# A change to a kernel

A Trainium2 kernel in raw Bass. Each change is traced through the code before it is run; then its result is given, and at the end why.

## The inputs

From the reference program:

~~~python
D_MODEL = 2048
BATCH = 1
SEQ = 256
DEPTH = 1
DEC_BATCH = 8
DEC_SEQ = 8
PAST_LEN = 256
PAGE_SIZE = 128
F32 = jnp.float32
N_META = 16
RMS_EPS = 1e-6
M_H = 4
M_DK = 128
M_DV = 256
M_CHUNK = 64
F_BIAS_INIT = 3.0
A_H = 8
A_DH = 128
IDX_H = 16
IDX_D = 64
TOPK_MAX = 256
Q_BLOCK = 128
REL_BUCKETS = 32
REL_MAX_DIST = 128
PEER_H = 8
PEER_DQ = 256
N_KEYS = 128
N_EXPERTS = N_KEYS * N_KEYS
PEER_TOPK = 16
PEER_BLOCK = 128
IN_SPLITS = (M_H * M_DK, M_H * M_DK, M_H * M_DV, M_H * M_DV, M_H, M_H,
             A_H * A_DH, A_H * A_DH, A_H * A_DH, IDX_H * IDX_D, IDX_D, IDX_H)
P_IN = sum(IN_SPLITS)
MIX = M_H * M_DV + A_H * A_DH
kernel_name = 'mlstm_dsa_peer_hybrid_step'
_drawn_inputs = setup_inputs
def setup_inputs(seed: int = 0) -> dict:
    key = jax.random.key(seed)
    ks = jax.random.split(key, 24)
    n_pages = PAST_LEN // PAGE_SIZE
    n_used = DEC_BATCH * n_pages
    n_pool = n_used + max(1, n_used // 4)
    def nrm(k, shape, s):
        return jax.random.normal(k, shape, F32) * s
    page_table = jax.random.permutation(ks[8], n_pool)[:n_used].reshape(DEC_BATCH, n_pages).astype(jnp.int32)
    return {
        'x_prompt': nrm(ks[0], (BATCH, SEQ, D_MODEL), 1.0),
        'x_sample': nrm(ks[1], (DEC_BATCH, DEC_SEQ, D_MODEL), 1.0),
        'cache_k': nrm(ks[2], (DEPTH, n_pool, PAGE_SIZE, A_H, A_DH), 1.0),
        'cache_v': nrm(ks[3], (DEPTH, n_pool, PAGE_SIZE, A_H, A_DH), 1.0),
        'cache_kidx': nrm(ks[4], (DEPTH, n_pool, PAGE_SIZE, IDX_D), 1.0),
        'state_C': nrm(ks[5], (DEPTH, DEC_BATCH, M_H, M_DK, M_DV), 0.1),
        'state_n': nrm(ks[6], (DEPTH, DEC_BATCH, M_H, M_DK), 0.1),
        'state_m': nrm(ks[7], (DEPTH, DEC_BATCH, M_H), 1.0),
        'page_table': page_table,
        'meta_tokens': nrm(ks[9], (N_META, D_MODEL), 1.0),
        'rel_bias': nrm(ks[10], (REL_BUCKETS, A_H), 0.5),
        'final_norm_g': 1.0 + nrm(ks[11], (D_MODEL,), 0.02),
        'norm1_g': 1.0 + nrm(ks[12], (DEPTH, D_MODEL), 0.02),
        'w_in': nrm(ks[13], (DEPTH, D_MODEL, P_IN), D_MODEL ** -0.5),
        'b_i': nrm(ks[14], (DEPTH, M_H), 0.1),
        'b_f': F_BIAS_INIT + nrm(ks[15], (DEPTH, M_H), 0.1),
        'mh_norm_g': 1.0 + nrm(ks[16], (DEPTH, M_H * M_DV), 0.02),
        'w_out': nrm(ks[17], (DEPTH, MIX, D_MODEL), MIX ** -0.5),
        'norm2_g': 1.0 + nrm(ks[18], (DEPTH, D_MODEL), 0.02),
        'peer_wq': nrm(ks[19], (DEPTH, D_MODEL, PEER_H * PEER_DQ), D_MODEL ** -0.5),
        'peer_k1': nrm(ks[20], (DEPTH, PEER_H, N_KEYS, PEER_DQ // 2), (PEER_DQ // 2) ** -0.5),
        'peer_k2': nrm(ks[21], (DEPTH, PEER_H, N_KEYS, PEER_DQ // 2), (PEER_DQ // 2) ** -0.5),
        'peer_u': nrm(ks[22], (DEPTH, N_EXPERTS, D_MODEL), D_MODEL ** -0.5),
        'peer_v': nrm(ks[23], (DEPTH, N_EXPERTS, D_MODEL), PEER_H ** -0.5),
    }
def setup_inputs(seed=0):
    import zlib
    import numpy as np
    out = dict(_drawn_inputs(seed))
    spreads = {}
    factors = {'final_norm_g': 8.423, 'b_f': 8.0, 'mh_norm_g': 3.107, 'norm2_g': 3.274}
    for name, (base, spread) in spreads.items():
        noise = np.random.default_rng([zlib.crc32(name.encode()), seed]).standard_normal(out[name].shape)
        drawn = base * np.exp(spread * noise) if base else spread * noise
        out[name] = __import__('jax').numpy.asarray(drawn.astype(out[name].dtype))
    for name, factor in factors.items():
        out[name] = (out[name] * factor).astype(out[name].dtype)
    return out
~~~

## The kernel

This version passes the check below. Parts that the changes do not touch are left out, as marked.

~~~python
from contextlib import ExitStack
import numpy as np
import concourse.bass as bass
from concourse import mybir
ALU = mybir.AluOpType
ACT = mybir.ActivationFunctionType
F32 = mybir.dt.float32
I32 = mybir.dt.int32
U32 = mybir.dt.uint32
FR = mybir.dt.float32r
AX_X = mybir.AxisListType.X
P = 128
D = 2048
KC = D // P
META, SEQ, SB, ST = 16, 256, 8, 8
TP = META + SEQ
TS = SB * ST
T = TP + TS
N = SEQ + TS
MH, DK, DV = 4, 128, 256
AH, DH = 8, 128
IH, ID = 16, 64
TOPK_P = 64
PAST, PAGE = 256, 128
TOPK_S = (PAST + ST) // 4
KS = PAST + ST
NK = 128
PH, PK = 8, 16
BUCKETS = 32
EPS = 1e-6
NEG = -1.0e30
GONE = -3.0e38
C_MQ, C_MK, C_MV, C_MO = 0, 512, 1024, 2048
C_IG, C_FG = 3072, 3076
C_AQ, C_AK, C_AV, C_IQ, C_IK, C_IW = 3080, 4104, 5128, 6152, 7176, 7240
J_MQ, J_MK, J_MV, J_MO, J_AQ, J_AK, J_AV, J_IQ = 0, 4, 8, 16, 24, 32, 40, 48
NJ = 56
NAT = [(0, 128), (128, 128), (256, 16), (TP, TS)]
XTILES = [(0, 128), (128, 128), (256, 80)]
NTILES = [(0, 128), (128, 128), (256, 64)]
BTW = 400
RW = 528
NU, NV, ND = 6, 6, 8
LAG = 20
HB = 16
LD = 256
SMALL_LOADS = 11
def bucket_of(rel):
    rel = np.maximum(rel, 0)
    half = BUCKETS // 2
    nf = np.maximum(rel, 1).astype(np.float32)
    scale = np.float32(np.log(128 / half))
    large = half + (np.log(nf / np.float32(half)).astype(np.float32) / scale * np.float32(BUCKETS - half)).astype(np.int32)
    return np.where(rel < half, rel, np.minimum(large, BUCKETS - 1))
def constants():
    p = np.arange(P)
    out = {}
    out["ident"] = np.eye(P)
    out["ones"] = np.ones((P, P))
    out["iota"] = np.tile(np.arange(P), (P, 1))
    s = np.arange(TP)
    out["causal_p"] = np.stack([np.where(s[None] <= META + 128 * i + p[:, None], 0, NEG) for i in range(2)], 1).reshape(P, -1)
    t = META + np.arange(SEQ)
    out["decay_p"] = np.stack([np.where(c + p[:, None] <= t[None], 0, NEG) for c, _ in NAT[:3]], 1).reshape(P, -1)
    r = np.arange(TS)
    same = r[:, None] // ST == r[None] // ST
    out["decay_s"] = np.where(same & (r[:, None] <= r[None]), 0, NEG)
    ks = np.arange(KS)
    out["causal_s"] = np.where(ks[None] <= PAST + (r % ST)[:, None], 0, NEG)
    out["head_row"] = (np.arange(MH)[:, None, None] == np.arange(MH)[None, :, None]).repeat(P, 2).reshape(MH, -1)
    out["spread_h"] = np.arange(IH)[:, None] == (p // ST)[None]
    out["same_t"] = (p % ST)[:, None] == np.tile(np.arange(ST), SB)[None]
    ht = np.arange(AH * ST)
    out["pick_b"] = ((r // ST)[:, None, None] == np.arange(SB)[None, :, None]) & ((r % ST)[:, None, None] == (ht % ST)[None, None])
    out["pick_b"] = out["pick_b"].reshape(TS, -1)
    out["flip"] = np.eye(P)[::-1]
    out["flip_t"] = np.kron(np.eye(AH), np.eye(ST)[::-1])
    out["bucket_hot"] = np.arange(BUCKETS)[:, None] == bucket_of(271 - np.arange(RW))[None]
    at, packed, col = {}, [], 0
    for name, a in out.items():
        at[name] = (col, a.shape)
        packed.append(np.pad(a.astype(np.float32), ((0, P - a.shape[0]), (0, 0))))
        col += a.shape[1]
    return at, np.concatenate(packed, 1)
def plan_jobs():
# ... lines 86 to 117 left out
    for i in range(3):
        jobs += [("x2n", i, q) for q in range(4)]
    return {k: n for n, k in enumerate(jobs)}
def build(nc, a, o, consts, const_at):
    JOB = plan_jobs()
    ctx = ExitStack()
    base = 16512
    def at(name, offset, shape, dt=F32):
        return nc.alloc_sbuf_tensor_at(name, shape, dt, offset=base + offset, align_bytes=4)
    def sem(name):
        return ctx.enter_context(nc.semaphore(name))
    U_DR, V_DR = a["peer_u"][0], a["peer_v"][0]
    ROUNDS = [PH * PK, PH * PK, PH * PK // 2]
    FIRST = [0, PH * PK, 2 * PH * PK]
    TOTAL = sum(ROUNDS)
    COLS = [P, P, TS]
    def tail_sync(sp, out, load_weights):
        for q in range(SB):
            evacuated(sp, ("sO", q))
        load_weights(2)
        for n, name in enumerate(("peer_k1", "peer_k2")):
            sp.dma_start(knat[n][:], a[name][0].rearrange("h k d -> k h d")).then_inc(S["knat_in"], 16)
        load_weights(3)
        sp.wait_ge(S["topk_read"], 1)
        g = a["final_norm_g"]
        sp.dma_start(gf[:], bass.AP(tensor=g.tensor, offset=g.offset, ap=[[0, P], [1, D]])).then_inc(S["gf_in"], 16)
        for t, (c, w) in enumerate(NTILES):
            sp.wait_ge(S["y_done"], t + 1)
            dst = o["y_prompt"][0][c:c + w] if t < 2 else o["y_sample"].rearrange("b t d -> (b t) d")
            out(dst, ynat[t][0:w, :])
    def tail_tensor(pe, open_bank, close, flip, norm_sum, weight_loop, loop_read):
# ... lines 149 to 174 left out
        for i in range(3):
            for q in range(4):
                b = open_bank(("x2n", i, q))
                for n in range(4):
                    mm = flip(b[:, n * P:(n + 1) * P], x2[:, 4 * q + n, P * i:P * i + P], P)
                close(mm)
        banks_idle(pe, ("x2n", 2, 3))
        for t, (c, w) in enumerate(NTILES):
            acc = bank[4 * (t % 2):4 * (t % 2) + 4]
            if t == 2:
                pe.wait_ge(S["y_done"], 1)
            for d in range(4):
                for n in range(4):
                    pe.matmul(acc[d][0:w, n * P:(n + 1) * P], h1T[:, 4 * d + n, c:c + w], ident[:], start=(n == 0), stop=False, skip_group_check=True)
            for j in range(ROUNDS[t]):
                r = FIRST[t] + j
                pe.wait_ge(S["diag_done"], r + 1)
                pe.wait_ge(v_in[r % NV], 16 * (r // NV + 1))
                for d in range(4):
                    mm = pe.matmul(acc[d][0:w, :], diag[r % ND][:, 0:w], vslot[r % NV][:, 512 * d:512 * d + 512],
                                   start=False, stop=(j == ROUNDS[t] - 1), skip_group_check=True)
                mm.then_inc(S["acc_done"], 1)
    def tail_scalar(act, link, square_all, root, loop_copy):
        for q in range(4):
            b = take(act, ("k12", q))
            give(nc.scalar.copy(kT12[:, 4 * q:4 * q + 4, :], b[:].rearrange("p (n w) -> p n w", n=4)), ("k12", q))
        act.wait_ge(S["proj_lo"], 2 + 2 * 18)
        act.wait_ge(S["proj_hi"], 2 + 2 * 18)
        square_all(1, h1T, squares2, lambda c: None)
        root(("norm2",), 1, N)
        for k in range(KC):
            act.wait_ge(S["x2_done"], k + 1)
            nc.scalar.copy(x2h[:, k, :], x2[:, k, 0:N]).then_inc(S["x2h_done"], 1)
        loop_copy(3, qqT[:, :, 0:N])
        for i in range(3):
            for q in range(4):
                b = take(act, ("pS", i, q))
                give(nc.scalar.copy(sc[i][:, 4 * q:4 * q + 4, :], b[:].rearrange("p (n w) -> p n w", n=4)), ("pS", i, q))
        for i in range(3):
            for q in range(4):
                b = take(act, ("x2n", i, q))
                give(nc.scalar.copy(x2n[i][:, 512 * q:512 * q + 512], b[:]), ("x2n", i, q))
        def gate_exp(i):
            act.wait_ge(S["best_done"], i + 1)
            nc.scalar.activation(gate[i][:], gate[i][:], ACT.Exp).then_inc(S["gate_exp"], 1)
        def row_scale(t):
            acc, w = bank[4 * (t % 2):4 * (t % 2) + 4], COLS[t]
            act.wait_ge(S["acc_done"], FIRST[t] + ROUNDS[t])
            for d in range(4):
                ins = nc.scalar.activation(ynat[t][0:w, 512 * d:512 * d + 512], acc[d][0:w, :], ACT.Square, accum_out=ssq[0:w, d:d + 1])
            ins.then_inc(S["sums_sq"], 1)
            act.wait_ge(S["sums_ms"], t + 1)
            nc.scalar.activation(ssq[0:w, 0:1], ssq[0:w, 0:1], ACT.Sqrt).then_inc(S["sums_rms"], 1)
        gate_exp(0)
        for t in range(3):
            for h in range(ROUNDS[t] // HB):
                batch = FIRST[t] // HB + h
                cols = slice(HB * h, HB * h + HB)
                act.wait_ge(S["dot_done"], HB * (batch + 1))
                nc.scalar.activation(dots[t % 2][:, cols], dots[t % 2][:, cols], ACT.Gelu).then_inc(S["gelu_done"], 1)
                if t == 0 and h in (1, 4):
                    gate_exp(1 if h == 1 else 2)
                if t and h == 1:
                    row_scale(t - 1)
                act.wait_ge(S["coef_done"], batch + 1)
                for j in range(HB * h, HB * h + HB):
                    r = FIRST[t] + j
                    if r >= ND:
                        act.wait_ge(S["acc_done"], r - ND + 1)
                    src = ident if t < 2 else ident2[:]
                    nc.scalar.activation(diag[r % ND][:, 0:COLS[t]], src, ACT.Copy, scale=coef[t % 2][:, j:j + 1]).then_inc(S["diag_done"], 1)
        row_scale(2)
    def tail_pool(pool):
        evacuated(pool, ("x2n", 2, 3))
        for r in range(TOTAL + LAG):
            if r < TOTAL:
                t = 0 if r < FIRST[1] else 1 if r < FIRST[2] else 2
                if r == FIRST[t]:
                    pool.wait_ge(S["e_done"], t + 1)
                rows_ = expert2 if t == 2 else expert[t]
                if r >= NU:
                    pool.wait_ge(S["dot_done"], r - NU + 1)
                nc.gpsimd.indirect_dma_start(out=uslot[r % NU][:], out_offset=None, in_=U_DR,
                                             in_offset=bass.IndirectOffsetOnAxis(ap=rows_[:, r - FIRST[t]:r - FIRST[t] + 1], axis=0)).then_inc(u_in[r % NU], 16)
            if r >= LAG:
                v = r - LAG
                t = 0 if v < FIRST[1] else 1 if v < FIRST[2] else 2
                rows_ = expert2 if t == 2 else expert[t]
                if v >= NV:
                    pool.wait_ge(S["acc_done"], v - NV + 1)
                nc.gpsimd.indirect_dma_start(out=vslot[v % NV][:], out_offset=None, in_=V_DR,
                                             in_offset=bass.IndirectOffsetOnAxis(ap=rows_[:, v - FIRST[t]:v - FIRST[t] + 1], axis=0)).then_inc(v_in[v % NV], 16)
    def tail_vector(dve, link, mean, loop_copy):
        for q in range(SB):
            evacuated(dve, ("sO", q))
        with dve.Fori(0, 4) as i:
            for c in range(4):
                dve.wait_ge(S["proj_mm"], i * 4 + (14 * 4 + 5 + c))
                dst = xT[:, bass.ds(i * 4 + c, 1), META:T]
                nc.vector.tensor_tensor(dst, dst, bank[c][:, 0:N].rearrange("p (a n) -> p a n", a=1), ALU.add)\
                    .then_inc(S["proj_lo" if c < 2 else "proj_hi"], 1)
        dve.wait_ge(S["proj_lo"], 2 + 2 * 18)
        dve.wait_ge(S["proj_hi"], 2 + 2 * 18)
# ... lines 278 to 292 left out
        def candidates(i, k):
            if k % 4 == 0:
                evacuated(dve, ("pS", i, k // 4))
            for r in range(2):
                top = best[:, k, 8 * r:8 * r + 8]
                link(nc.vector.max(top, sc[i][:, k, :]))
                link(nc.vector.max_index(besti[:, k, 8 * r:8 * r + 8], top, sc[i][:, k, :]))
                if r == 0:
                    link(nc.vector.match_replace(sc[i][:, k, :], top, sc[i][:, k, :], GONE))
        def pair_sums(i):
            evacuated(dve, ("pS", 2, 3))
            cview = cand[:].rearrange("p h (k j) -> p h k j", k=PK)
            link(nc.vector.tensor_tensor(cview, rows4(side(best, 0)), cols4(side(best, 1)), ALU.add))
            link(nc.vector.tensor_copy(bestf[:], besti[:]))
        def best_pairs(i, h):
            for r in range(2):
                top = sums[:, h, 8 * r:8 * r + 8]
                link(nc.vector.max(top, cand[:, h, :]))
                link(nc.vector.max_index(pair[:, h, 8 * r:8 * r + 8], top, cand[:, h, :]))
                if r == 0:
                    link(nc.vector.match_replace(cand[:, h, :], top, cand[:, h, :], GONE))
        def places(i):
            nc.vector.tensor_tensor(gate[i][:], sums[:], sums[:, :, 0:1].to_broadcast([P, PH, PK]), ALU.subtract).then_inc(S["best_done"], 1)
            link(nc.vector.tensor_scalar(place[:, 0], pair[:], 4, None, ALU.logical_shift_right))
            link(nc.vector.tensor_scalar(place[:, 1], pair[:], 15, None, ALU.bitwise_and))
            link(nc.vector.tensor_copy(placef[:], place[:]))
        def key_of(n):
            link(nc.vector.tensor_tensor(equal[:], rows4(placef[:, n]), cols4(iota[:, 0:PK].rearrange("p (h k) -> p h k", h=1).to_broadcast([P, PH, PK])), ALU.is_equal))
            link(nc.vector.tensor_tensor(equal[:], equal[:], cols4(side(bestf, n)), ALU.mult))
            link(nc.vector.tensor_reduce(slot[:, n, :].rearrange("p (h k) -> p h k", h=PH), equal[:], AX_X, ALU.add))
        def gates_and_rows(i):
            link(nc.vector.scalar_tensor_tensor(expert[i][:], slot_of[i][:, 0, :], float(NK), slot_of[i][:, 1, :], ALU.mult, ALU.add))
            dve.wait_ge(S["gate_exp"], i + 1)
            link(nc.vector.tensor_reduce(gsum[:, 0:PH], gate[i][:], AX_X, ALU.add))
            link(nc.vector.reciprocal(gsum[:, PH:2 * PH], gsum[:, 0:PH]))
            ins = nc.vector.tensor_tensor(gate[i][:], gate[i][:], gsum[:, PH:2 * PH].rearrange("p (h a) -> p h a", a=1).to_broadcast([P, PH, PK]), ALU.mult)
            if i == 2:
                link(ins)
                flat = gate[2][:].rearrange("p h k -> p (h k)")
                for n in range(2):
                    half = slice(TS * n, TS * n + TS)
                    nc.vector.tensor_copy(expert2[half, :], expert[2][half, half])
                    ins = nc.vector.tensor_copy(gate2[half, :], flat[half, half])
            ins.then_inc(S["e_done"], 1)
        def topk_step(i, u):
            if u < 2 * PH:
                candidates(i, u)
            elif u == 2 * PH:
                pair_sums(i)
            elif u <= 3 * PH:
                best_pairs(i, u - 2 * PH - 1)
            elif u == 3 * PH + 1:
                places(i)
            elif u <= 3 * PH + 3:
                key_of(u - 3 * PH - 2)
        STEPS = 3 * PH + 4
        slot_of = [slot, slot, slot]
        for u in range(STEPS):
            topk_step(0, u)
        gates_and_rows(0)
        link(nc.vector.tensor_tensor(ident2[:], ident[:, 0:TS], ident[:, TS:P], ALU.add))
        def coefficients(batch):
            t = 0 if batch < FIRST[1] // HB else 1 if batch < FIRST[2] // HB else 2
            h = batch - FIRST[t] // HB
            cols = slice(HB * h, HB * h + HB)
            weight = gate[t][:].rearrange("p h k -> p (h k)") if t < 2 else gate2[:]
            dve.wait_ge(S["gelu_done"], batch + 1)
            nc.vector.tensor_tensor(coef[t % 2][:, cols], dots[t % 2][:, cols], weight[:, cols], ALU.mult).then_inc(S["coef_done"], 1)
        def row_out(t):
            acc, w = bank[4 * (t % 2):4 * (t % 2) + 4], COLS[t]
            dve.wait_ge(S["sums_sq"], t + 1)
            link(nc.vector.tensor_reduce(gsum[0:w, 0:1], ssq[0:w, 0:4], AX_X, ALU.add))
            nc.vector.tensor_scalar(ssq[0:w, 0:1], gsum[0:w, 0:1], 1.0 / D, EPS, ALU.mult, ALU.add).then_inc(S["sums_ms"], 1)
            dve.wait_ge(S["sums_rms"], t + 1)
            link(nc.vector.reciprocal(gsum[0:w, 1:2], ssq[0:w, 0:1]))
            if t == 0:
                dve.wait_ge(S["gf_in"], 16)
            for d in range(4):
                part = slice(512 * d, 512 * d + 512)
                ins = nc.vector.scalar_tensor_tensor(ynat[t][0:w, part], acc[d][0:w, :], gsum[0:w, 1:2], gf[0:w, part], ALU.mult, ALU.mult)
            ins.then_inc(S["y_done"], 1)
        for t in range(3):
            evacuated(dve, ("x2n", t, 3))
            for j in range(ROUNDS[t]):
                r = FIRST[t] + j
                dve.wait_ge(u_in[r % NU], 16 * (r // NU + 1))
                nc.vector.tensor_tensor_reduce(uslot[r % NU][:], uslot[r % NU][:], x2n[t][:], 1.0, 0.0, ALU.mult, ALU.add,
                                               dots[t % 2][:, j:j + 1]).then_inc(S["dot_done"], 1)
                if r >= HB and r % HB == 3:
                    coefficients(r // HB - 1)
                if t and j == 2 * HB + 6:
                    row_out(t - 1)
                if t == 0:
                    if 2 <= j < 2 + STEPS:
                        topk_step(1, j - 2)
                    if j == 2 + STEPS + HB:
                        gates_and_rows(1)
                    if 50 <= j < 50 + STEPS:
                        topk_step(2, j - 50)
                    if j == 50 + STEPS + HB:
                        gates_and_rows(2)
                        dve.sem_inc(S["topk_read"], 1)
        coefficients(TOTAL // HB - 1)
        row_out(2)
    with ctx:
        NC0 = 3 * P
        c0 = at("c0", 0, [P, NC0])
        ident, ones, iota = c0[:, 0:P], c0[:, P:2 * P], c0[:, 2 * P:3 * P]
        gcol = at("gcol", 1536, [P, 56])
        rnorm = at("rnorm", 5888, [P, T])
        small = 7232
        xT = at("xT", 8192, [P, KC, T])
        h1T = xT[:, :, META:T]
        PR = 29696
        CH = T * 4
        projT = at("projT", PR, [P, NJ, T])
        xnat = at("xnat", PR, [P, 3, D])
        WR = PR + NJ * CH
# ... lines 411 to 413 left out
        NR = WR + 33024 + KC * CH
# ... lines 415 to 428 left out
        CS = NR + 41024
        c1 = at("c1", CS, [P, const_at["bucket_hot"][0] - NC0])
        def const(name):
            c, shape = const_at[name]
            return c1[0:shape[0], c - NC0:c - NC0 + shape[1]]
# ... lines 434 to 462 left out
        ML = PR + J_MV * CH
# ... lines 464 to 468 left out
        AV = PR + J_AV * CH
        qz = at("qz", AV, [P, SB * (TS + ST)])
        kwz = at("kwz", AV + 2304, [TS, SB, DK])
        MX = WR + 33024
# ... lines 473 to 485 left out
        SI = PR + 16384
# ... lines 487 to 496 left out
        SW = NR + 16448
# ... lines 498 to 504 left out
        X2 = 29696
        x2h = at("x2h", X2, [P, KC, N], FR)
        x2l = at("x2l", X2 + 20480, [P, KC, N], FR)
        x2 = at("x2", X2 + 40960, [P, KC, 3 * P])
        squares2 = [at(f"squares2_{n}", X2 + 65536 + 1280 * n, [P, N]) for n in range(2)]
        qqT = at("qqT", WR + 33024, [P, KC, 3 * P])
        knat = [at(f"knat{n}", 162560 + 8192 * n, [P, PH, P]) for n in range(2)]
        kT12 = at("kT12", 178944, [P, 2 * PH, P])
        x2n = [at(f"x2n{n}", o_, [P, D]) for n, o_ in enumerate((162560, 170752, 187136))]
        sc = [at(f"sc{n}", o_, [P, 2 * PH, NK]) for n, o_ in enumerate((98304, 195328, 203520))]
        TK = 132096
        best = at("best", TK, [P, 2 * PH, PK])
        besti = at("besti", TK + 1024, [P, 2 * PH, PK], U32)
        bestf = at("bestf", TK + 2048, [P, 2 * PH, PK])
        pair = at("pair", TK + 3072, [P, PH, PK], U32)
        sums = at("sums", TK + 3584, [P, PH, PK])
        gsum = at("gsum", TK + 4096, [P, 2 * PH])
        slot = at("slot", TK + 4160, [P, 2, PH * PK])
        QD = WR + 33024
        cand = at("cand", QD, [P, PH, PK * PK])
        equal = at("equal", QD + 8192, [P, PH, PK, PK])
        place = at("place", QD + 16384, [P, 2, PH, PK], U32)
        placef = at("placef", QD + 17408, [P, 2, PH, PK])
        expert = [at(f"expert{n}", 2048 + 512 * n, [P, PH * PK], I32) for n in range(3)]
        gate = [at(f"gate{n}", 3584 + 512 * n, [P, PH, PK]) for n in range(3)]
        dots = [at(f"dots{n}", 5120 + 512 * n, [P, PH * PK]) for n in range(2)]
        coef = [at(f"coef{n}", 6144 + 512 * n, [P, PH * PK]) for n in range(2)]
        expert2 = at("expert2", small, [P, PH * PK // 2], I32)
        gate2 = at("gate2", small + 256, [P, PH * PK // 2])
        ssq = at("ssq", small + 512, [P, 4])
        ident2 = at("ident2", 137600, [P, 64])
        uslot = [at(f"uslot{n}", X2 + 8192 * n, [P, D]) for n in range(NU)]
        vslot = [at(f"vslot{n}", X2 + 8192 * (NU + n), [P, D]) for n in range(NV)]
        diag = [at(f"diag{n}", X2 + 8192 * (NU + NV) + 512 * n, [P, P]) for n in range(ND)]
        gf = at("gf", QD, [P, D])
        ynat = [at(f"ynat{n}", o_, [P, D]) for n, o_ in enumerate((195328, 203520, 178944))]
        bank = [ctx.enter_context(nc.psum_tensor(f"bank{i}", [P, 512], F32)) for i in range(8)]
        rb_dram = nc.dram_tensor("rb_dram", (AH, RW), F32).ap()
        bank_free = [sem(f"bank_free{i}") for i in range(8)]
        mm_ready = sem("mm_ready")
        S = {n: sem(n) for n in (
            "const_in", "ki_sent", "v_sent", "m_sent", "nsa_done", "attn_done", "small_in", "x_in",
            "gatew_in", "bhot_in", "bt_in", "act_step", "vec_step", "square", "square_used",
            "rnorm_sqrt", "rnorm_done", "xn_done", "xnh_done", "xnl_done", "w_hi", "w_lo", "w_in0", "w_in1",
            "proj_mm", "proj_lo", "proj_hi", "gates", "gates_ln", "rows_done", "rows_exp", "ones_set",
            "decay_done", "kw_done", "hn", "ssq", "rms", "cout_sent", "c_in0", "c_in1", "c_sent0", "c_sent1",
            "qz_zero", "kwz_done", "natk_sent0", "natk_sent1", "out_sent", "row_sent", "relu_used", "logit_done",
            "exp_done", "prob_done", "iqz_zero", "iqz_done", "kin_in0", "kin_in1", "wz_done", "keepS_done",
            "qpad_zero", "qpad_done", "k_in0", "k_in1", "v_in0", "v_in1", "logitS_done", "expS_done", "probS_done",
            "x2_done", "x2h_done", "x2l_done", "qq_dup", "knat_in", "cand_done", "best_done", "gate_exp", "e_done",
            "dot_done", "gelu_done", "coef_done", "diag_done", "acc_done", "sums_sq", "sums_ms", "sums_rms", "y_done", "gf_in", "topk_read",
        )}
        u_in = [sem(f"u_in{n}") for n in range(NU)]
        v_in = [sem(f"v_in_{n}") for n in range(NV)]
        def take(eng, key):
            eng.wait_ge(mm_ready, JOB[key] + 1)
            return bank[JOB[key] % 8]
        def give(ins, key):
            return ins.then_inc(bank_free[JOB[key] % 8], 1)
        def evacuated(eng, key):
            eng.wait_ge(bank_free[JOB[key] % 8], JOB[key] // 8 + 1)
        def banks_idle(eng, key, which=range(8)):
            for b in which:
                n = (JOB[key] - b) // 8 + 1
                if n > 0:
                    eng.wait_ge(bank_free[b], n)
# ... lines 571 to 580 left out
        def _(sp):
            def out(dst, src):
                outs_sent[0] += 1
                sp.dma_start(dst, src).then_inc(S["out_sent"], 16)
            def load_weights(n):
                w, col, iters = w_parts[n]
                with sp.Fori(0, iters) as i:
                    for s in range(2):
                        sp.wait_ge(S["proj_mm"], (i + w_first[n]) * 4 + 2 * (s + 1))
                        src = w.rearrange("(k p) n -> p k n", p=P)[:, :, bass.ds(i * (2 * LD) + (col + LD * s), LD)]
                        sp.dma_start(wring[s][:], src).then_inc(S[f"w_in{s}"], 16)
            sp.dma_start(c0[:], consts[:, 0:NC0]).then_inc(S["const_in"], 16)
            xp, xs, mt = a["x_prompt"][0], a["x_sample"].rearrange("b t d -> (b t) d"), a["meta_tokens"]
# ... lines 594 to 600 left out
            sp.dma_start(grow[48:56, :], a["mh_norm_g"][0].rearrange("(k p) -> k p", p=P)).then_inc(S["small_in"], 16)
            sp.dma_start(c1[:], consts[:, NC0:NC0 + c1.shape[1]]).then_inc(S["small_in"], 16)
            sp.dma_start(bi[:], a["b_i"].rearrange("a h -> h a")).then_inc(S["small_in"], 16)
            sp.dma_start(bf[:], a["b_f"].rearrange("a h -> h a")).then_inc(S["small_in"], 16)
# ... lines 605 to 616 left out
            sp.dma_start(bhot[:], consts[0:BUCKETS, cb:cb + RW]).then_inc(S["bhot_in"], 16)
            def rows_out(name, i, c=None):
                c0_, w_ = NAT[i]
                if i < 3:
                    dst = o[f"{name}_prompt"][0, 0]
                    dst = dst.rearrange("t h d -> t (h d)") if name != "kidx" else dst
                    dst = dst[c0_:c0_ + w_]
                else:
                    dst = o[f"{name}_sample"][0].rearrange("b t h d -> (b t) (h d)") if name != "kidx" \
                        else o[f"{name}_sample"][0].rearrange("b t d -> (b t) d")
                if c is not None:
                    dst = dst[:, c:c + 512]
                return dst
# ... lines 630 to 644 left out
            def load_C(h):
                s = h % 2
                sp.dma_start(C0[s][:, :, 0:DV], a["state_C"][0][:, h].rearrange("b k v -> k b v")).then_inc(S[f"c_in{s}"], 16)
# ... lines 648 to 670 left out
            src = bass.AP(tensor=rb_dram.tensor, offset=rb_dram.offset, ap=[[1, P], [RW, AH], [1, BTW]])
            sp.dma_start(bt_raw[:], src).then_inc(S["bt_in"], 16)
            for h in range(AH):
                src = bass.AP(tensor=rb_dram.tensor, offset=rb_dram.offset + RW * h + 8, ap=[[1, ST], [1, KS]])
                sp.dma_start(bs_raw[ST * h:ST * h + ST], src).then_inc(S["bt_in"], 16)
            page = [sp.value_load(pages[0:1, n:n + 1], min_val=0, max_val=a["cache_k"].shape[1] - 1) for n in range(2 * SB)]
            for b in range(SB):
# ... lines 678 to 685 left out
            for b in range(SB):
# ... lines 687 to 690 left out
                for g in range(2):
                    sp.dma_start(kpage[s][:, g, :], a["cache_k"][0, page[2 * b + g]].rearrange("t h d -> t (h d)")).then_inc(S[f"k_in{s}"], 16)
                    sp.dma_start(vpage[s][:, g, :], a["cache_v"][0, page[2 * b + g]].rearrange("t h d -> t (h d)")).then_inc(S[f"v_in{s}"], 16)
                sp.dma_start(vnew[s][:], av_nat[ST * b:ST * b + ST, 3, :]).then_inc(S[f"v_in{s}"], 16)
            tail_sync(sp, out, load_weights)
            sp.wait_ge(S["out_sent"], 16 * outs_sent[0])
        @block.tensor
        def _(pe):
            def open_bank(key):
                if JOB[key] >= 8:
                    pe.wait_ge(bank_free[JOB[key] % 8], JOB[key] // 8)
                return bank[JOB[key] % 8]
            def close(mm):
                mm.then_inc(mm_ready, 1)
            def flip(out_, in_, rows):
                return pe.transpose(out_, in_, ident[0:rows, 0:rows])
            def norm_sum(key, turn, width, squares_):
                b = open_bank(key)
                for c in range(KC):
                    pe.wait_ge(S["square"], KC * turn + c + 1)
                    mm = pe.matmul(b[:, 0:width], ones, squares_[c % 2][:, 0:width], start=(c == 0), stop=(c == KC - 1))
                    if c < KC - 1:
                        mm.then_inc(S["square_used"], 1)
                close(mm)
            def weight_loop(n, rhs):
                first, iters, width = w_first[n], w_parts[n][2], N if n > 1 else T
                with pe.Fori(0, iters) as i:
                    for s in range(2):
                        if n == 2:
                            pe.wait_ge(S[f"w_in{s}"], (i + (first + 1)) * 16)
                        for c in range(2):
                            dst_ = bank[2 * s + c][:, 0:width]
                            if n != 2:
                                pe.wait_ge(S["w_lo"], i * 4 + (split_from[n] + 2 * s + c + 1))
                            pe.wait_ge(S["proj_lo" if s == 0 else "proj_hi"], (i + first) * 2 + (c + 1))
                            for k in range(KC):
                                if n == 2:
# ... lines 728 to 733 left out
            def loop_read(n):
                done = 2 + 2 * (w_first[n] + w_parts[n][2])
                pe.wait_ge(S["proj_lo"], done)
                pe.wait_ge(S["proj_hi"], done)
# ... lines 738 to 901 left out
            for q in range(SB):
# ... lines 903 to 929 left out
                evacuated(pe, ("sP", q))
                pe.wait_ge(S[f"v_in{q % 2}"], 48 * (q // 2 + 1))
                for h in range(AH):
                    cols = slice(ST * h, ST * h + ST)
# ... lines 934 to 939 left out
        def _(act):
            steps = [0]
            def link(ins):
                steps[0] += 1
                ins.then_inc(S["act_step"], 1)
                act.wait_ge(S["act_step"], steps[0])
            def square_all(turn, src, squares_, ready):
                for c in range(KC):
                    ready(c)
                    if c >= 2:
                        act.wait_ge(S["square_used"], (KC - 1) * turn + c - 1)
                    nc.scalar.activation(squares_[c % 2][:, 0:src.shape[2]], src[:, c, :], ACT.Square).then_inc(S["square"], 1)
            def root(key, turn, width):
                evacuated(act, key)
                nc.scalar.activation(rnorm[:, 0:width], rnorm[:, 0:width], ACT.Sqrt).then_inc(S["rnorm_sqrt"], 1)
            def loop_copy(n, dst):
                first, iters, width = w_first[n], w_parts[n][2], dst.shape[2]
                def high(i, c):
                    if c % 2 == 0:
                        act.wait_ge(S[f"w_in{c // 2}"], (i + (first + 1)) * 16)
                    act.wait_ge(S["proj_mm"], (i + first) * 4 + (c + 3))
                    nc.scalar.copy(wh[n][c % 2][:], wring[c // 2][:, :, P * (c % 2):P * (c % 2) + P]).then_inc(S["w_hi"], 1)
# ... lines 962 to 974 left out
            def x_ready(c):
                if c % 4 == 0:
                    for i in range(3):
                        evacuated(act, ("x", i, c // 4))
# ... lines 979 to 1063 left out
        @block.gpsimd
        def _(pool):
            evacuated(pool, ("iw",))
            evacuated(pool, ("gcols",))
            nc.gpsimd.memset(mv_nat[:, :, :, DV:DV + 1], 1.0).then_inc(S["ones_set"], 1)
            evacuated(pool, ("nat", 3, 3))
            nc.gpsimd.memset(qz[:], 0.0).then_inc(S["qz_zero"], 1)
            evacuated(pool, ("nout",))
            nc.gpsimd.memset(iqz[:], 0.0)
            nc.gpsimd.memset(wz[:], 0.0).then_inc(S["iqz_zero"], 1)
            pool.wait_ge(S["iqz_done"], 1)
            pool.wait_ge(S["attn_done"], 1)
            nc.gpsimd.memset(qpad[:], 0.0).then_inc(S["qpad_zero"], 1)
            tail_pool(pool)
        @block.vector
        def _(dve):
            steps = [0]
            def link(ins):
                steps[0] += 1
                ins.then_inc(S["vec_step"], 1)
                dve.wait_ge(S["vec_step"], steps[0])
            def mean(key, turn, width):
                b = take(dve, key)
                give(nc.vector.tensor_scalar(rnorm[:, 0:width], b[:, 0:width], 1.0 / D, EPS, ALU.mult, ALU.add), key)
                dve.wait_ge(S["rnorm_sqrt"], turn + 1)
                nc.vector.reciprocal(rnorm[:, 0:width], rnorm[:, 0:width]).then_inc(S["rnorm_done"], 1)
                dve.wait_ge(S["rnorm_done"], turn + 1)
            def loop_copy(n, dst):
                first, iters, width = w_first[n], w_parts[n][2], dst.shape[2]
                def low(i, c):
                    dve.wait_ge(S["w_hi"], i * 4 + (split_from[n] + c + 1))
                    part = slice(P * (c % 2), P * (c % 2) + P)
                    nc.vector.tensor_tensor(wl[c // 2][:, :, part], wring[c // 2][:, :, part], wh[n][c % 2][:].bitcast(F32), ALU.subtract)\
                        .then_inc(S["w_lo"], 1)
                def copy_last(i, c):
                    dve.wait_ge(S["proj_mm"], (i + (first - 1)) * 4 + (5 + c))
                    nc.vector.tensor_copy(dst[:, bass.ds(i * 4 + (c - 4), 1), :], bank[c][:, 0:width].rearrange("p (a t) -> p a t", a=1))\
                        .then_inc(S["proj_hi"], 1)
# ... lines 1102 to 1147 left out
            nc.vector.tensor_tensor(wrow[:, TP:T].rearrange("h (b t) -> h b t", t=ST), rrow[:, TP:T].rearrange("h (b t) -> h b t", t=ST),
                                    m0[:].rearrange("h (b a) -> h b a", a=1).to_broadcast([MH, SB, ST]), ALU.add).then_inc(S["rows_done"], 1)
            dve.wait_ge(S["ones_set"], 1)
            for i, (_, w) in enumerate(NAT):
# ... lines 1152 to 1167 left out
            for n in range(2):
                b = take(dve, ("bias", n))
                give(nc.vector.tensor_copy(brow[:, n * (RW // 2):(n + 1) * (RW // 2)], b[0:AH, 0:RW // 2]), ("bias", n))
            def head_output(b, rows_, i, e, turn, key, ht):
                s0, s1, s2 = (st[0:rows_, n + i:n + i + 1] for n in (0, 2, 4))
                link(nc.vector.tensor_scalar(s1, b[0:rows_, DV:DV + 1], -1.0, None, ALU.mult))
# ... lines 1174 to 1178 left out
                link(nc.vector.tensor_tensor_reduce(cout[0:rows_, :], ht[0:rows_, :], ht[0:rows_, :], 1.0, 0.0, ALU.mult, ALU.add, s2))
                nc.vector.tensor_scalar(s2, s2, 1.0 / DV, EPS, ALU.mult, ALU.add).then_inc(S["ssq"], 1)
                dve.wait_ge(S["rms"], turn)
                link(nc.vector.reciprocal(s0, s2))
                nc.vector.tensor_scalar(ht[0:rows_, :], ht[0:rows_, :], s0, None, ALU.mult).then_inc(S["hn"], 1)
            def mix_in(b, h, width, col, key):
                for c in range(2):
                    ins = nc.vector.scalar_tensor_tensor(mixT[:, 2 * h + c, col:col + width], b[:, c * width:(c + 1) * width], gcol[:, 48 + 2 * h + c:49 + 2 * h + c],
                                                         projT[:, J_MO + 2 * h + c, META + col:META + col + width], ALU.mult, ALU.mult)
                give(ins, key)
# ... lines 1189 to 1260 left out
            for i in range(2):
# ... lines 1262 to 1277 left out
                for h in range(AH + 1):
# ... lines 1279 to 1287 left out
                    if h:
                        k = i * AH + h - 1
                        dve.wait_ge(S["exp_done"], k + 1)
                        link(nc.vector.reciprocal(st[:, 4 + k % 2:5 + k % 2], st[:, 2 + k % 2:3 + k % 2]))
                        nc.vector.tensor_scalar(logit[k % 2][:], logit[k % 2][:], st[:, 4 + k % 2:5 + k % 2], None, ALU.mult).then_inc(S["prob_done"], 1)
            dve.wait_ge(S["iqz_zero"], 1)
            for e in range(2):
# ... lines 1295 to 1317 left out
            link(nc.vector.tensor_scalar(keepS[:], scoreS[:], -2.0e38, NEG, ALU.is_gt, ALU.mult))
            nc.vector.tensor_tensor(keepS[:], keepS[:], const("causal_s"), ALU.add).then_inc(S["keepS_done"], 1)
            dve.wait_ge(S["qpad_zero"], 1)
            for h in range(AH):
                ins = nc.vector.tensor_copy(qpad[:, :, (TS + ST) * h:(TS + ST) * h + ST], projT[:, J_AQ + h, TP:T].rearrange("p (b t) -> p b t", t=ST))
            ins.then_inc(S["qpad_done"], 1)
            for q in range(SB + 1):
                if q < SB:
                    if q >= 2:
                        take(dve, ("sP", q - 2))
                    b = take(dve, ("sL", q))
                    give(nc.vector.scalar_tensor_tensor(logitS[q % 2][:], b[0:AH * ST, 0:KS], scale_a, biasS[:], ALU.mult, ALU.add), ("sL", q))
                    evacuated(dve, ("sL", q))
                    nc.vector.tensor_reduce(stS[:, q % 2:q % 2 + 1], logitS[q % 2][:], AX_X, ALU.max, negate=True).then_inc(S["logitS_done"], 1)
                    dve.wait_ge(S["expS_done"], q + 1)
                    link(nc.vector.reciprocal(top8S[:, 0:1], stS[:, 2 + q % 2:3 + q % 2]))
                    nc.vector.tensor_scalar(logitS[q % 2][:], logitS[q % 2][:], top8S[:, 0:1], None, ALU.mult).then_inc(S["probS_done"], 1)
            tail_vector(dve, link, mean, loop_copy)
INS = ["x_prompt", "x_sample", "cache_k", "cache_v", "cache_kidx", "state_C", "state_n", "state_m", "page_table",
       "meta_tokens", "rel_bias", "final_norm_g", "norm1_g", "w_in", "b_i", "b_f", "mh_norm_g", "w_out", "norm2_g",
       "peer_wq", "peer_k1", "peer_k2", "peer_u", "peer_v"]
OUTS = [("y_prompt", (1, SEQ, D)), ("y_sample", (SB, ST, D)),
        ("k_prompt", (1, 1, TP, AH, DH)), ("v_prompt", (1, 1, TP, AH, DH)), ("kidx_prompt", (1, 1, TP, ID)),
        ("C_prompt", (1, 1, MH, DK, DV)), ("n_prompt", (1, 1, MH, DK)), ("m_prompt", (1, 1, MH)),
        ("k_sample", (1, SB, ST, AH, DH)), ("v_sample", (1, SB, ST, AH, DH)), ("kidx_sample", (1, SB, ST, ID)),
        ("C_sample", (1, SB, MH, DK, DV)), ("n_sample", (1, SB, MH, DK)), ("m_sample", (1, SB, MH))]
def kernel(**inputs):
    import concourse.bacc as bacc
    from concourse.bass_utils import run_bass_kernel_spmd
    nc = bacc.Bacc("TRN2", target_bir_lowering=False, num_devices=1)
    arrays, a, o = {}, {}, {}
    for name in INS:
        arrays[f"in_{name}"] = np.ascontiguousarray(inputs[name])
        dt = mybir.dt.from_np(arrays[f"in_{name}"].dtype)
        a[name] = nc.dram_tensor(f"in_{name}", arrays[f"in_{name}"].shape, dt, kind="ExternalInput").ap()
    for name, shape in OUTS:
        o[name] = nc.dram_tensor(f"out_{name}", shape, F32, kind="ExternalOutput").ap()
    const_at, packed = constants()
    arrays["in_constants"] = packed
    consts = nc.dram_tensor("in_constants", packed.shape, F32, kind="ExternalInput").ap()
    build(nc, a, o, consts, const_at)
    r = run_bass_kernel_spmd(nc, [arrays], core_ids=[0])
    return tuple(r.results[0][f"out_{name}"] for name, _ in OUTS)
~~~

## The check

Each version is built for the chip and then run in the instruction-level simulator with its race detector on. The run must end, and the outputs must be finite and agree with the reference within bounds. A version can fail by a data race, a semaphore race, a deadlock, NaN or inf, wrong values, a read of memory that it has not written, or a refusal by the build. The simulator fills memory that was never written with NaN and refuses most reads of bytes that still belong to an earlier tile.

## Change 1, to the kernel above

~~~diff
--- before.py
+++ after.py
@@ -40,9 +40,7 @@
 NTILES = [(0, 128), (128, 128), (256, 64)]
 BTW = 400
 RW = 528
-NU, NV, ND = 6, 6, 8
-LAG = 20
-HB = 16
+NG, ND = 6, 8
 LD = 256
 SMALL_LOADS = 11
 def bucket_of(rel):
@@ -126,7 +124,7 @@
         return nc.alloc_sbuf_tensor_at(name, shape, dt, offset=base + offset, align_bytes=4)
     def sem(name):
         return ctx.enter_context(nc.semaphore(name))
-    U_DR, V_DR = a["peer_u"][0], a["peer_v"][0]
+    UV_DR = a["peer_uv"]
     ROUNDS = [PH * PK, PH * PK, PH * PK // 2]
     FIRST = [0, PH * PK, 2 * PH * PK]
     TOTAL = sum(ROUNDS)
@@ -189,9 +187,9 @@
             for j in range(ROUNDS[t]):
                 r = FIRST[t] + j
                 pe.wait_ge(S["diag_done"], r + 1)
-                pe.wait_ge(v_in[r % NV], 16 * (r // NV + 1))
+                pe.wait_ge(row_in[r % NG], 16 * (r // NG + 1))
                 for d in range(4):
-                    mm = pe.matmul(acc[d][0:w, :], diag[r % ND][:, 0:w], vslot[r % NV][:, 512 * d:512 * d + 512],
+                    mm = pe.matmul(acc[d][0:w, :], diag[r % ND][:, 0:w], rows_in[r % NG][:, D + 512 * d:D + 512 * d + 512],
                                    start=False, stop=(j == ROUNDS[t] - 1), skip_group_check=True)
                 mm.then_inc(S["acc_done"], 1)
     def tail_scalar(act, link, square_all, root, loop_copy):
@@ -227,43 +225,26 @@
             nc.scalar.activation(ssq[0:w, 0:1], ssq[0:w, 0:1], ACT.Sqrt).then_inc(S["sums_rms"], 1)
         gate_exp(0)
         for t in range(3):
-            for h in range(ROUNDS[t] // HB):
-                batch = FIRST[t] // HB + h
-                cols = slice(HB * h, HB * h + HB)
-                act.wait_ge(S["dot_done"], HB * (batch + 1))
-                nc.scalar.activation(dots[t % 2][:, cols], dots[t % 2][:, cols], ACT.Gelu).then_inc(S["gelu_done"], 1)
-                if t == 0 and h in (1, 4):
-                    gate_exp(1 if h == 1 else 2)
-                if t and h == 1:
+            for j in range(ROUNDS[t]):
+                r = FIRST[t] + j
+                act.wait_ge(S["dot_done"], r + 1)
+                nc.scalar.activation(dots[t % 2][:, j:j + 1], dots[t % 2][:, j:j + 1], ACT.Gelu).then_inc(S["gelu_done"], 1)
+                if t == 0 and j in (31, 80):
+                    gate_exp(1 if j == 31 else 2)
+                if t and j == 4:
                     row_scale(t - 1)
-                act.wait_ge(S["coef_done"], batch + 1)
-                for j in range(HB * h, HB * h + HB):
-                    r = FIRST[t] + j
-                    if r >= ND:
-                        act.wait_ge(S["acc_done"], r - ND + 1)
-                    src = ident if t < 2 else ident2[:]
-                    nc.scalar.activation(diag[r % ND][:, 0:COLS[t]], src, ACT.Copy, scale=coef[t % 2][:, j:j + 1]).then_inc(S["diag_done"], 1)
         row_scale(2)
     def tail_pool(pool):
         evacuated(pool, ("x2n", 2, 3))
-        for r in range(TOTAL + LAG):
-            if r < TOTAL:
-                t = 0 if r < FIRST[1] else 1 if r < FIRST[2] else 2
-                if r == FIRST[t]:
-                    pool.wait_ge(S["e_done"], t + 1)
-                rows_ = expert2 if t == 2 else expert[t]
-                if r >= NU:
-                    pool.wait_ge(S["dot_done"], r - NU + 1)
-                nc.gpsimd.indirect_dma_start(out=uslot[r % NU][:], out_offset=None, in_=U_DR,
-                                             in_offset=bass.IndirectOffsetOnAxis(ap=rows_[:, r - FIRST[t]:r - FIRST[t] + 1], axis=0)).then_inc(u_in[r % NU], 16)
-            if r >= LAG:
-                v = r - LAG
-                t = 0 if v < FIRST[1] else 1 if v < FIRST[2] else 2
-                rows_ = expert2 if t == 2 else expert[t]
-                if v >= NV:
-                    pool.wait_ge(S["acc_done"], v - NV + 1)
-                nc.gpsimd.indirect_dma_start(out=vslot[v % NV][:], out_offset=None, in_=V_DR,
-                                             in_offset=bass.IndirectOffsetOnAxis(ap=rows_[:, v - FIRST[t]:v - FIRST[t] + 1], axis=0)).then_inc(v_in[v % NV], 16)
+        for t in range(3):
+            pool.wait_ge(S["e_done"], t + 1)
+            ids = expert2 if t == 2 else expert[t]
+            for j in range(ROUNDS[t]):
+                r = FIRST[t] + j
+                if r >= NG:
+                    pool.wait_ge(S["acc_done"], r - NG + 1)
+                nc.gpsimd.indirect_dma_start(out=rows_in[r % NG][:], out_offset=None, in_=UV_DR,
+                                             in_offset=bass.IndirectOffsetOnAxis(ap=ids[:, j:j + 1], axis=0)).then_inc(row_in[r % NG], 16)
     def tail_vector(dve, link, mean, loop_copy):
         for q in range(SB):
             evacuated(dve, ("sO", q))
@@ -351,13 +332,14 @@
             topk_step(0, u)
         gates_and_rows(0)
         link(nc.vector.tensor_tensor(ident2[:], ident[:, 0:TS], ident[:, TS:P], ALU.add))
-        def coefficients(batch):
-            t = 0 if batch < FIRST[1] // HB else 1 if batch < FIRST[2] // HB else 2
-            h = batch - FIRST[t] // HB
-            cols = slice(HB * h, HB * h + HB)
+        def diagonal(t, j):
+            r = FIRST[t] + j
             weight = gate[t][:].rearrange("p h k -> p (h k)") if t < 2 else gate2[:]
-            dve.wait_ge(S["gelu_done"], batch + 1)
-            nc.vector.tensor_tensor(coef[t % 2][:, cols], dots[t % 2][:, cols], weight[:, cols], ALU.mult).then_inc(S["coef_done"], 1)
+            src = ident if t < 2 else ident2[:]
+            dve.wait_ge(S["gelu_done"], r + 1)
+            if r >= ND:
+                dve.wait_ge(S["acc_done"], r - ND + 1)
+            nc.vector.tensor_scalar(diag[r % ND][:, 0:COLS[t]], src, dots[t % 2][:, j:j + 1], weight[:, j:j + 1], ALU.mult, ALU.mult).then_inc(S["diag_done"], 1)
         def row_out(t):
             acc, w = bank[4 * (t % 2):4 * (t % 2) + 4], COLS[t]
             dve.wait_ge(S["sums_sq"], t + 1)
@@ -375,24 +357,26 @@
             evacuated(dve, ("x2n", t, 3))
             for j in range(ROUNDS[t]):
                 r = FIRST[t] + j
-                dve.wait_ge(u_in[r % NU], 16 * (r // NU + 1))
-                nc.vector.tensor_tensor_reduce(uslot[r % NU][:], uslot[r % NU][:], x2n[t][:], 1.0, 0.0, ALU.mult, ALU.add,
-                                               dots[t % 2][:, j:j + 1]).then_inc(S["dot_done"], 1)
-                if r >= HB and r % HB == 3:
-                    coefficients(r // HB - 1)
-                if t and j == 2 * HB + 6:
+                dve.wait_ge(row_in[r % NG], 16 * (r // NG + 1))
+                u = rows_in[r % NG][:, 0:D]
+                nc.vector.tensor_tensor_reduce(u, u, x2n[t][:], 1.0, 0.0, ALU.mult, ALU.add, dots[t % 2][:, j:j + 1]).then_inc(S["dot_done"], 1)
+                if j:
+                    diagonal(t, j - 1)
+                elif t:
+                    diagonal(t - 1, ROUNDS[t - 1] - 1)
+                if t and j == 7:
                     row_out(t - 1)
                 if t == 0:
                     if 2 <= j < 2 + STEPS:
                         topk_step(1, j - 2)
-                    if j == 2 + STEPS + HB:
+                    if j == 2 + STEPS + 8:
                         gates_and_rows(1)
                     if 50 <= j < 50 + STEPS:
                         topk_step(2, j - 50)
-                    if j == 50 + STEPS + HB:
+                    if j == 50 + STEPS + 8:
                         gates_and_rows(2)
                         dve.sem_inc(S["topk_read"], 1)
-        coefficients(TOTAL // HB - 1)
+        diagonal(2, ROUNDS[2] - 1)
         row_out(2)
     with ctx:
         NC0 = 3 * P
@@ -528,14 +512,12 @@
         expert = [at(f"expert{n}", 2048 + 512 * n, [P, PH * PK], I32) for n in range(3)]
         gate = [at(f"gate{n}", 3584 + 512 * n, [P, PH, PK]) for n in range(3)]
         dots = [at(f"dots{n}", 5120 + 512 * n, [P, PH * PK]) for n in range(2)]
-        coef = [at(f"coef{n}", 6144 + 512 * n, [P, PH * PK]) for n in range(2)]
         expert2 = at("expert2", small, [P, PH * PK // 2], I32)
         gate2 = at("gate2", small + 256, [P, PH * PK // 2])
         ssq = at("ssq", small + 512, [P, 4])
         ident2 = at("ident2", 137600, [P, 64])
-        uslot = [at(f"uslot{n}", X2 + 8192 * n, [P, D]) for n in range(NU)]
-        vslot = [at(f"vslot{n}", X2 + 8192 * (NU + n), [P, D]) for n in range(NV)]
-        diag = [at(f"diag{n}", X2 + 8192 * (NU + NV) + 512 * n, [P, P]) for n in range(ND)]
+        rows_in = [at(f"rows_in{n}", X2 + 16384 * n, [P, 2 * D]) for n in range(NG)]
+        diag = [at(f"diag{n}", X2 + 16384 * NG + 512 * n, [P, P]) for n in range(ND)]
         gf = at("gf", QD, [P, D])
         ynat = [at(f"ynat{n}", o_, [P, D]) for n, o_ in enumerate((195328, 203520, 178944))]
         bank = [ctx.enter_context(nc.psum_tensor(f"bank{i}", [P, 512], F32)) for i in range(8)]
@@ -552,10 +534,9 @@
             "exp_done", "prob_done", "iqz_zero", "iqz_done", "kin_in0", "kin_in1", "wz_done", "keepS_done",
             "qpad_zero", "qpad_done", "k_in0", "k_in1", "v_in0", "v_in1", "logitS_done", "expS_done", "probS_done",
             "x2_done", "x2h_done", "x2l_done", "qq_dup", "knat_in", "cand_done", "best_done", "gate_exp", "e_done",
-            "dot_done", "gelu_done", "coef_done", "diag_done", "acc_done", "sums_sq", "sums_ms", "sums_rms", "y_done", "gf_in", "topk_read",
+            "dot_done", "gelu_done", "diag_done", "acc_done", "sums_sq", "sums_ms", "sums_rms", "y_done", "gf_in", "topk_read",
         )}
-        u_in = [sem(f"u_in{n}") for n in range(NU)]
-        v_in = [sem(f"v_in_{n}") for n in range(NV)]
+        row_in = [sem(f"row_in{n}") for n in range(NG)]
         def take(eng, key):
             eng.wait_ge(mm_ready, JOB[key] + 1)
             return bank[JOB[key] % 8]
@@ -1348,10 +1329,14 @@
     arrays, a, o = {}, {}, {}
     for name in INS:
         arrays[f"in_{name}"] = np.ascontiguousarray(inputs[name])
+        if name in ("peer_u", "peer_v"):
+            continue
         dt = mybir.dt.from_np(arrays[f"in_{name}"].dtype)
         a[name] = nc.dram_tensor(f"in_{name}", arrays[f"in_{name}"].shape, dt, kind="ExternalInput").ap()
     for name, shape in OUTS:
         o[name] = nc.dram_tensor(f"out_{name}", shape, F32, kind="ExternalOutput").ap()
+    arrays["in_peer_uv"] = np.concatenate([arrays.pop("in_peer_u")[0], arrays.pop("in_peer_v")[0]], 1)
+    a["peer_uv"] = nc.dram_tensor("in_peer_uv", arrays["in_peer_uv"].shape, F32, kind="ExternalInput").ap()
     const_at, packed = constants()
     arrays["in_constants"] = packed
     consts = nc.dram_tensor("in_constants", packed.shape, F32, kind="ExternalInput").ap()
~~~

### Trace

1. The diff, hunk by hunk.
 - Constants: `NU, NV, LAG, HB` go; `NG, ND = 6, 8` arrive.
 - `UV_DR` replaces `U_DR, V_DR`.
 - PE loop: waits on `row_in[r % NG]` and reads columns `D..2D` of `rows_in`.
 - ACT loop: one Gelu per round on column `j`; `gate_exp` at j = 31 and 80; `row_scale(t - 1)` at j = 4; the `diag` writes and their waits leave ACT.
 - Pool loop: one gather of 2·D columns per round, gated by `acc_done`.
 - DVE: `diagonal(t, j)` replaces `coefficients`; it waits on `gelu_done` and `acc_done` and increments `diag_done`.
 - DVE loop: the dot works in place on `rows_in[..][:, 0:D]`, `diagonal` lags by one round, `row_out(t - 1)` moves to j = 7, and the `gates_and_rows` offsets change.
 - Allocations: `rows_in` replaces `uslot`/`vslot`, `coef` goes, `diag` is rebased.
 - Semaphores: `coef_done`, `u_in`, `v_in` go; `row_in` arrives.
 - Host: `in_peer_uv` is the concatenation of the two tables.

2. Host and names. `arrays` still receives both tables, then `pop` removes them, and `[0]` drops DEPTH, giving 16384 x 4096. The `continue` skips their dram tensors. The added lines put `a["peer_uv"]` in place before `build`. Columns 0..2047 are u and 2048..4095 are v, which matches `u = rows_in[r % NG][:, 0:D]` on DVE and `D + 512 * d` on PE. The host side is consistent.

3. Space. `rows_in` spans 29696 to 29696 + 6·16384 = 128000, and `diag` spans 128000 to 132096, which is `TK`. The replaced buffers covered the same 98304 + 4096 bytes. Question: the upper half was formerly filled only from v-round 0, after a lag of 20; is it now overwritten too early? `sc[0]` at 98304..106496 lies under `rows_in[4]` (95232..111616). It is consumed by `topk_step(0, u)`, which precedes `gates_and_rows(0)`, and Pool begins with `pool.wait_ge(S["e_done"], t + 1)`. `x2` ends at 95232; its transposes are covered by `evacuated(pool, ("x2n", 2, 3))`. Both close.

4. Slot reuse. Round r = 6 waits `acc_done` >= 1, so round 0's matmuls are finished. Those waited for `diag_done` >= 1, which DVE raised after `gelu_done` >= 1, itself after `dot_done` >= 1. So both the dot's in-place write and the PE read precede the new gather. The last round, 319, waits for 314, which is round 313, also in slot 1. Each `row_in` semaphore has one DMA in flight at a time. PE and DVE touch different halves of a slot.

5. `diag` reuse: round 8 waits `acc_done` >= 1, so `diag[0]` has been read. The new instruction `tensor_scalar(diag, src, dots col, weight col, mult, mult)` has two pointer scalars, both fp32 and both from partition 0; the Trainium skill's Vector engine page asks that two [P, 1] scalars share a dtype, which holds. Everything is in SBUF. The dots column was last written by Gelu on ACT, and `dve.wait_ge(S["gelu_done"], r + 1)` orders that. The gate column for t = 0 was complete before `e_done` 1, which Pool waited on before the gather that DVE waits for through `row_in`. For t = 1 and 2 the same chain passes through `e_done` 2 and 3.

6. Lag-one pipeline in the first rounds of t = 0. DVE j = 0: dot 0, no diagonal. j = 1: needs row 1 (no Pool gate, since r < 6), dot 1, then `diagonal(0, 0)` waits `gelu_done` >= 1; ACT supplies it after dot 0. A middle round, r = 60: Pool waits `acc_done` >= 55, round 54; its diagonal was issued with dot 55. There is no cycle in the plain pipeline.

7. `gate_exp` placement. `STEPS` = 28. `places(1)` is u = 25, at j = 27, raising `best_done` to 2. ACT waits for it after Gelu 31, so DVE has already passed it. `gates_and_rows(1)` runs at j = 2 + 28 + 8 = 38 and needs `gate_exp` >= 2. Before it DVE has needed Gelu only through 37 from ACT, and `gate_exp(1)` blocks nothing. `places(2)` is at j = 75, ACT waits after Gelu 80, and DVE needs `gate_exp` 3 at j = 86. These close.

8. `row_scale` against `row_out`: do they still meet when Gelu and diagonal are per round? On ACT at t = 1, the order is Gelu for j = 0..4, so `gelu_done` reaches 128 + 5 = 133. Then `row_scale(0)` runs before any later Gelu. Its first wait is `acc_done` >= 128. Round 127's diagonal comes from DVE at t = 1, j = 0 via `diagonal(t - 1, ROUNDS[t - 1] - 1)`, needing `gelu_done` >= 128, which is available. PE finishes round 127, so this wait is met. The four Squares run and `sums_sq` becomes 1. Then ACT executes `act.wait_ge(S["sums_ms"], t + 1)`, i.e. `sums_ms` >= 1.

9. The only increment of `sums_ms` is in `row_out`, which DVE calls for t - 1 = 0 at `if t and j == 7`. DVE on the way, t = 1:
 - j = 5: dot 133, then `diagonal(1, 4)`, r = 132, needs `gelu_done` >= 133. Available.
 - j = 6: dot 134, then `diagonal(1, 5)`, r = 133, needs `gelu_done` >= 134.
 The 134th increment belongs to the Gelu of j = 5, which follows `row_scale(0)` in ACT's order. ACT stands at `sums_ms` >= 1, and DVE stands at `gelu_done` >= 134 before reaching j = 7. Even past that, j = 7 calls `diagonal(1, 6)`, needing 135, ahead of `row_out`.

10. Can anything else release either side? `gelu_done` is incremented by ACT alone, once per round; `sums_ms` by DVE alone. Pool and PE increment neither. Both engines take their waits in program order. The earlier arrangement had `row_out` at j = 38 while the last coefficients before it (j = 35, batch 9) needed only the Gelu batch ACT issues before `row_scale`; the changed positions no longer have that property.

11. Other places. `row_out` at t = 2 repeats the same pattern, but is never reached. `ynat[0]` over `sc[1]` is written after `topk_step(1)` ended at j = 29 of t = 0. `gf` at `QD` is still gated by `topk_read`, raised at j = 86 after the last use of `cand` and `placef`. No fault is seen there. Unseen parts of `tail_tensor` and `tail_vector` do not bear on the two waits.

12. Weighing. The cycle of steps 8 and 9 does not depend on timing: ACT waits for `sums_ms` = 1 after Gelu 132, and DVE waits for Gelu 133 before `row_out(0)`. No race or illegal operand was found that is met before it. The forecast is a hang in the early rounds of the second prompt tile.

Verdict before the run: it deadlocks (chance of passing: 3 in 100).

### Result

The version deadlocked.

~~~text
DeadlockException: Deadlock detected!
simulate(): machine quiescent with 17 timeline(s) still parked — deadlock:
  core 0 I-11310: parked on SemWait { wait: SyncWait { sync_type: semaphore, id: 186, ant_name: Some("gelu_done"), wait_mode: sem_ge_imm, wait_value: Some(134), wait_reg: None }, receive_overhead_ns: 11 }
  core 0 I-4370: parked on SemWait { wait: SyncWait { sync_type: semaphore, id: 187, ant_name: Some("diag_done"), wait_mode: sem_ge_imm, wait_value: Some(134), wait_reg: None }, receive_overhead_ns: 12 }
  core 0 I-6631: parked on SemWait { wait: SyncWait { sync_type: semaphore, id: 190, ant_name: Some("sums_ms"), wait_mode: sem_ge_imm, wait_value: Some(1), wait_reg: None }, receive_overhead_ns: 8 }
[cut]
~~~

## Trying a fix

Steps 8 and 9 found this. I-6631 is ACT at `sums_ms` 1, I-11310 is DVE at `gelu_done` 134 for `diagonal(1, 5)`, and I-4370 is PE at `diag_done` 134. Delaying `row_scale` until Gelu j = 6 supplies 135 before `row_out` at j = 7.

~~~diff
--- before.py
+++ after.py
@@ -232,5 +232,5 @@
                 if t == 0 and j in (31, 80):
                     gate_exp(1 if j == 31 else 2)
-                if t and j == 4:
+                if t and j == 6:
                     row_scale(t - 1)
         row_scale(2)
~~~

At t = 1, `diagonal(1, 5)` and `diagonal(1, 6)` need `gelu_done` 134 and 135, both raised before `row_scale(0)`; Gelu j = 6 needs only dot 134. At t = 2 the counts become 262 and 263. `acc_done` 128 or 256 comes from the diagonal at j = 0. Banks and slots keep their guards. The remaining risk is a fault in the later rounds, which no run has reached. Chance of passing: 90 in 100.

The patched version passed the check.

The run confirms that both tile changes and the final `row_scale(2)` now complete with outputs within bounds; the patched version was not run on a chip. The patch cures the cycle and keeps every part of the change. It gives up only the earlier place of the `row_scale` Squares, which now stand behind two more Gelus. Moving `row_out` to DVE's j = 5 would also mend the order; no run tested that.

## Why change 1 failed

The rule comes from the code: each engine takes its waits in program order, so a two-way exchange must not stand behind a wait that the partner can satisfy only after its own side of the exchange.

In the passing kernel `row_out` stood at j = 38, and the last `coefficients` before it needed Gelu batch 9, which ACT issues before `row_scale`.

A chip would likely hang too (not run): the Trainium skill's page on debugging hangs lists an unsatisfiable set of semaphore waits as a cause.

The trace in hindsight. The forecast of the trace was right, for the real cause. Steps 8 and 9 decided it, and step 10's comparison with the passing kernel holds.

The patched version keeps the combined gather, the slot reuse, the layout and the two pointer scalars of `diagonal`, so the doubts closed in steps 2 to 7 are settled as far as the simulator goes. Step 11 noted the same pattern at t = 2; the same changed line covers it. That step also set aside the unseen parts of `tail_tensor` and `tail_vector`; nothing about the cycle rested on them.

To carry over. When batched hand-offs between two engines become per-round ones, recount for each two-way exchange which per-round increment each engine needs before it reaches its side, and whether the other engine issues that increment before its own blocking wait.
